# A change to a kernel

A Trainium2 kernel in raw Bass for eight cores. Each change is traced through the code before it is run; then its result is given, and at the end why.

## The inputs

From the reference program:

~~~python
D_MODEL = 2048
BATCH = 2
SEQ = 4096
DEPTH = 1
HEAD_DIM = 128
N_HEADS_DIL = 8
D_DIL = N_HEADS_DIL * HEAD_DIM
DIL_PATTERNS = ((128, 1), (512, 4), (2048, 16))
BLOCK = 128
N_GROUPS_SG = 4
SG_CHUNK = 128
SG_GROUP_DIM = 128
D_SG = N_GROUPS_SG * SG_GROUP_DIM
N_HEADS_MEM = 4
D_MEM_ATTN = N_HEADS_MEM * HEAD_DIM
N_MEM = 256
D_MIX = D_DIL + D_SG + D_MEM_ATTN
D_IN_PROJ = 3 * D_DIL + 2 * D_SG + D_MEM_ATTN
N_BUCKETS = 32
MAX_DISTANCE = 2048
D_FF = -(-(8 * D_MODEL) // (3 * 256)) * 256
DEEPNORM_ALPHA = (2 * DEPTH) ** 0.25
DEEPNORM_BETA = (8 * DEPTH) ** -0.25
LN_EPS = 1e-5
kernel_name = "hybrid_dilated_sgmlp_memxattn_deepnorm_block"
def setup_inputs(seed: int = 0) -> dict:
    key = jax.random.key(seed)
    ks = jax.random.split(key, 20)
    n = jax.random.normal
    f32 = jnp.float32
    return {
        "x": n(ks[0], (BATCH, SEQ, D_MODEL), f32),
        "mem": n(ks[1], (BATCH, N_MEM, D_MODEL), f32),
        "w_in": n(ks[2], (DEPTH, D_MODEL, D_IN_PROJ), f32) * D_MODEL ** -0.5,
        "rel_bias": n(ks[3], (N_BUCKETS, N_HEADS_DIL), f32) * 0.5,
        "sg_ln_g": 1.0 + 0.02 * n(ks[4], (DEPTH, D_SG), f32),
        "sg_ln_b": 0.02 * n(ks[5], (DEPTH, D_SG), f32),
        "w_spatial": n(ks[6], (DEPTH, N_GROUPS_SG, SG_CHUNK, SG_CHUNK), f32) * SG_CHUNK ** -0.5,
        "b_spatial": 1.0 + 0.02 * n(ks[7], (DEPTH, N_GROUPS_SG, SG_CHUNK), f32),
        "w_mem_kv": n(ks[8], (DEPTH, D_MODEL, 2 * D_MEM_ATTN), f32) * D_MODEL ** -0.5,
        "w_out": n(ks[9], (DEPTH, D_MIX, D_MODEL), f32) * (D_MIX ** -0.5 * DEEPNORM_BETA),
        "ln1_g": 1.0 + 0.02 * n(ks[10], (DEPTH, D_MODEL), f32),
        "ln1_b": 0.02 * n(ks[11], (DEPTH, D_MODEL), f32),
        "w_gate": n(ks[12], (DEPTH, D_MODEL, D_FF), f32) * D_MODEL ** -0.5,
        "w_up": n(ks[13], (DEPTH, D_MODEL, D_FF), f32) * D_MODEL ** -0.5,
        "w_down": n(ks[14], (DEPTH, D_FF, D_MODEL), f32) * (D_FF ** -0.5 * DEEPNORM_BETA),
        "ln2_g": 1.0 + 0.02 * n(ks[15], (DEPTH, D_MODEL), f32),
        "ln2_b": 0.02 * n(ks[16], (DEPTH, D_MODEL), f32),
    }
~~~

## The kernel

This version passes the check below. Parts that the changes do not touch are left out, as marked.

~~~python
import contextlib
import math
import numpy as np
import concourse.bass as bass
import concourse.mybir as mybir
from concourse.bass_utils import run_bass_kernel_spmd
F32 = mybir.dt.float32
BF16 = mybir.dt.bfloat16
AF = mybir.ActivationFunctionType
ALU = mybir.AluOpType
K = 1024
NF = 44
ALPHA = float(2.0 ** 0.25)
SCALE = float(128.0 ** -0.5)
LN_EPS = 1e-5
TZROW = 128 * 385 + 128
SBUF_BASE = 16512
GROW = 384
VOWN, VR1H, VR4H, V16A = 0, 1, 2, 3
NVST = 12
KS = [range(0, 1), range(1, 2)] + [range(2 * i, 2 * i + 2) for i in range(1, 7)] + [range(14, 15), range(15, 16)]
KG = [range(4 * i, 4 * i + 4) for i in range(4)]
KA = list(range(8, 16)) + list(range(7))
KB = KA + [7]
MEM_OF = {0: [0, 1], 1: [2], 2: [3], 3: [4], 4: [5], 5: [6], 6: [7], 7: []}
GU_ORDER = [(0, 0), (1, 0), (0, 1), (1, 1)] + [(f, tb) for f in range(2, NF) for tb in range(2)]
DN_ORDER = ([(c, t) for c in range(6) for t in range(8)] + [(6, t) for t in range(4)] + [(7, t) for t in range(4)]
            + [(c, t) for t in range(4, 8) for c in (6, 7)])
OWN_T = list(range(16, 24))
HALO_T = list(range(15, -1, -1))
V_ORDER = [(p, t) for p in range(4) for t in OWN_T] + [(p, t) for p in range(4) for t in HALO_T]
V_SEQ = {pt: n for n, pt in enumerate(V_ORDER)}
def head_units(h):
    units = [("r1", i) for i in range(4)] + [("r4", i) for i in range(4)] + [("r16", i) for i in range(4)]
    for j, i in enumerate(MEM_OF[h]):
        units.insert(6 + 4 * j, ("mem", i))
    return units
def feed_plan(sizes, n):
    left, pos, plan = sum(sizes), 0, []
    ends = [sum(sizes[:g + 1]) for g in range(len(sizes))]
    for i in range(n):
        q = -(-left // (2 * (n - i)))
        slots = []
        for _ in range(2):
            m = min(q, left)
            slots.append((m, [g for g, e in enumerate(ends) if pos < e <= pos + m]))
            pos, left = pos + m, left - m
        plan.append(slots)
    return plan
# ... lines 50 to 69 left out
def cols(t, start, step, n):
    return t[:, start:start + step * (n - 1) + 1:step]
def build_program():
    nc = bass.Bass("TRN2", target_bir_lowering=False)
    def din(name, shape):
        return nc.dram_tensor(name, shape, F32, kind="ExternalInput")
# ... lines 76 to 85 left out
    d_wout = din("wout", [4, 128, 16 * 512])
    d_wgu = din("wgu", [NF, 128, 16 * 256])
    d_wd = din("wd", [8, 128, NF * 256])
# ... lines 89 to 96 left out
    d_ln2g = din("ln2g", [1, 2048])
    d_ln2b = din("ln2b", [1, 2048])
    d_rel = din("rel", [32, 8])
    d_oh = din("oh", [33, 3 * 384])
    d_out = nc.dram_tensor("out", [1024, 2048], F32, kind="ExternalOutput")
    d_g = nc.dram_tensor("gtab", [1, 24 * GROW], F32)
    d_tz = nc.dram_tensor("tz", [1, 24 * TZROW], F32)
    d_vd = nc.dram_tensor("vd", [4, 3072 * 256], BF16)
    d_x1 = nc.dram_tensor("x1d", [1024, 2048], F32)
    d_wob = nc.dram_tensor("wob", [4, 128, 16 * 512], BF16)
    def bcast_rows(handle, n):
        return bass.AP(handle, 0, [[0, 128], [1, n]])
    def piece(handle, i):
        return handle.ap()[i].rearrange("p (k c) -> p k c", c=256)
    def A(name, shape, dt, off):
        return nc.alloc_sbuf_tensor_at(name, shape, dt, offset=SBUF_BASE + int(off))
    xTh = A("xTh", [128, 4, 16, 512], BF16, 0)
    uw = A("uw", [128, 16, 512], BF16, 128 * K)
    xTo = A("xTo", [128, 16, 1024], BF16, 64 * K)
    ocatT = A("ocatT", [128, 16, 1024], BF16, 96 * K)
    ring = [A(f"ring{i}", [128, 16, 256], BF16, (128 + 8 * i) * K) for i in range(4)]
    def headset(b, off):
        return dict(QT=A(f"QT{b}", [128, 1024], BF16, off), Q16=A(f"QS{b}", [128, 16, 64], BF16, off + 2 * K),
                    KN=A(f"KN{b}", [128, 1536], BF16, off + 4 * K), KH=A(f"KH{b}", [128, 16, 128], BF16, off + 7 * K),
                    KO=A(f"KO{b}", [128, 16, 64], BF16, off + 11 * K))
# ... lines 122 to 163 left out
    xb = [A("xb0", [128, 2048], BF16, 152 * K), A("xb1", [128, 2048], BF16, 156 * K)]
    stats_c = A("stats_c", [128, 8, 4, 6], F32, 204 * K)
    mv_c = A("mv_c", [128, 8, 4], F32, 204 * K + 768)
    ln1g = A("ln1g", [128, 2048], F32, 196 * K)
    gu = [A("gu0", [128, 16, 256], BF16, 188 * K), A("gu1", [128, 16, 256], BF16, 180 * K),
          A("gu2", [128, 16, 256], BF16, 172 * K)]
    hTa = A("hTa", [128, 32, 1024], BF16, 0)
    hTb = A("hTb", [128, 12, 1024], BF16, 96 * K)
    sgt = [A("sgt0", [128, 512], F32, 196 * K), A("sgt1", [128, 512], F32, 198 * K)]
    wdb = [A("wdA", [128, NF, 256], BF16, 128 * K), A("wdB", [128, NF, 256], BF16, 150 * K)]
    Y0 = A("Y0", [128, 8, 256], F32, 120 * K)
    Y1 = A("Y1", [128, 4, 8, 256], F32, 64 * K)
    Y5 = A("Y5", [128, 8, 256], F32, 172 * K)
    Yr = [A(f"Yr{i}", [128, 512], F32, (180 + 2 * i if i < 3 else 204) * K) for i in range(4)]
    ln2g = A("ln2g", [128, 2048], F32, 186 * K)
    ln2b = A("ln2b", [128, 2048], F32, 194 * K)
    stats_d = A("stats_d", [128, 8, 8, 6], F32, 202 * K)
    mv_d = A("mv_d", [128, 8, 4], F32, 203 * K + 512)
    def hT_ap(f, cs):
        return hTa[:, f, cs] if f < 32 else hTb[:, f - 32, cs]
    def Yc(c):
        return Y0[:, :, :] if c == 0 else Y1[:, c - 1, :, :] if c < 5 else Y5[:, :, :]
    def Yt(c, t):
        return Yc(c)[:, t, :] if c < 6 else Yr[t % 4][:, (c - 6) * 256:(c - 5) * 256]
    def xtile(k, t):
        if t < 16:
            return xTh[:, t // 4, k, (t % 4) * 128:(t % 4 + 1) * 128]
        return xTo[:, k, (t - 16) * 128:(t - 15) * 128]
    st_of, pt_of, st_prev, pt_prev = unit_buffers()
    qk_plan = {h: feed_plan([16] * 8, len(head_units(h))) for h in range(7)}
    wo_plan = feed_plan([15] * 8, 12)
    def qk_names(h):
        own = [("q", h, 0), ("q", h, 1), ("ko", h, 0), ("ko", h, 1)]
        halo = [("kh", h, tb) for tb in ((3, 2, 1, 0) if h < 7 else (3, 0, 1, 2))]
        return halo + own if h == 7 else own + halo
    def by_dve(name):
        if name[0] == "v":
            return V_SEQ[name[1:]] % 2 == 0
        if name[0] == "km":
            return name[1] % 2 == 0
        if name[0] == "vm":
            return name[2] % 2 == 0
        return name[0] in ("ko", "kh") and name[2] in ((0,) if name[0] == "ko" else (3, 1))
    with contextlib.ExitStack() as st:
        psf = [st.enter_context(nc.psum_tensor(f"psf{i}", [128, 512], F32)) for i in range(8)]
        def sem(name):
            return st.enter_context(nc.semaphore(name))
        full = [sem(f"full{b}") for b in range(8)]
        free = [sem(f"free{b}") for b in range(8)]
# ... lines 213 to 216 left out
        vg_in = [sem(f"vg_in{s}") for s in range(4)]
        mem_in, kvs_in = sem("mem_in"), [sem("kvs_in0"), sem("kvs_in1")]
        g_out, tz_out = sem("g_out"), sem("tz_out")
        vst_out = [sem(f"vst_out{i}") for i in range(NVST)]
        v1_in, v4_in, v16_in = sem("v1_in"), sem("v4_in"), sem("v16_in")
        t1_in, t4_in, t16_in = sem("t1_in"), sem("t4_in"), sem("t16_in")
        wo_in, wob_out = [sem(f"wo_in{c}") for c in range(4)], sem("wob_out")
        xc0_in, xr_in = sem("xc0_in"), [sem(f"xr_in{i}") for i in range(3)]
        x1_out = [sem(f"x1_out{t}") for t in range(8)]
        gu_in, wd_in = [sem(f"gu_in{i}") for i in range(3)], [sem("wd_in0"), sem("wd_in1")]
        y_in, out_done = [sem(f"y_in{c}") for c in range(6)], sem("out_done")
        yr_in, yr_out = [sem(f"yr_in{i}") for i in range(4)], [sem(f"yr_out{i}") for i in range(4)]
        consts = sem("consts")
        sg_var, sg_std, vln_ready, mixed = sem("sg_var"), sem("sg_std"), sem("vln_ready"), sem("mixed")
        t16o_set = sem("t16o_set")
        p_ready = [sem(f"p_ready{i}") for i in range(4)]
        rdm_ready, rden, normed = sem("rdm_ready"), sem("rden"), sem("normed")
        ln1_var, ln1_std, x1_piece, xb_piece = sem("ln1_var"), sem("ln1_std"), sem("x1_piece"), sem("xb_piece")
        ln2_var, ln2_std, y_piece = sem("ln2_var"), sem("ln2_std"), sem("y_piece")
        dve_step, act_step = sem("dve_step"), sem("act_step")
        PS = {}
        def bank(name):
            return psf[PS[name][0]]
        def wait_full(e, name):
            e.wait_ge(full[PS[name][0]], PS[name][1])
        def wait_free(e, name):
            e.wait_ge(free[PS[name][0]], PS[name][1])
        p_nth, p_n = {}, [0] * 4
        for h in range(8):
# ... lines 246 to 250 left out
        with nc.Block() as block:
            @block.tensor
            def _(e):
                def begin(name):
                    n = len(PS)
                    PS[name] = (n % 8, n // 8 + 1)
                    if n >= 8:
                        e.wait_ge(free[n % 8], n // 8)
                    return psf[n % 8]
                GT = [(g, tb) for g in range(4) for tb in range(2)]
                for g, tb in GT:
                    begin(("u", g, tb))
                for s in range(10):
# ... lines 264 to 269 left out
                    else:
                        for g, tb in GT:
                            for k in KS[s]:
                                ins = e.matmul(bank(("u", g, tb))[:, :], lhsT=uw[:, k, g * 128:(g + 1) * 128],
                                               rhs=xTo[:, k, tb * 512:(tb + 1) * 512], start=False, stop=(k == 15))
                            ins.then_inc(full[PS["u", g, tb][0]], 1)
                def group(name, lhs, rhs, width=512, n=16):
                    ps = begin(name)
                    for k in range(n):
                        ins = e.matmul(ps[:, 0:width], lhsT=lhs(k), rhs=rhs(k), start=(k == 0), stop=(k == n - 1))
                    ins.then_inc(full[PS[name][0]], 1)
# ... lines 281 to 292 left out
                def v_group(p, t):
                    group(("v", p, t), lambda k: xtile(k, t), lambda k: ring[p][:, k, :], 256)
                def mix_group(i):
                    g, half = i // 2, i % 2
                    pv = begin(("mix", i))[:, :].rearrange("p (c i) -> p c i", i=128)
                    e.wait_ge(vln_ready, 4 * half + 4)
                    for ch in range(4):
                        ins = e.matmul(pv[:, ch, :], lhsT=vln[:, 4 * half + ch, g * 128:(g + 1) * 128], rhs=wsTm[:, g, :],
                                       start=True, stop=True)
                    ins.then_inc(full[PS["mix", i][0]], 1)
# ... lines 303 to 316 left out
                def halo_values(p):
                    for t in HALO_T:
                        if p == 0 and t % 4 == 3:
                            e.wait_ge(xth_in[t // 4], 32)
                        v_group(p, t)
                def qm_groups(heads, slot, loads):
                    e.wait_ge(ring_in[slot], 16 * loads)
                    for h in heads:
                        for tb in range(2):
                            group(("qm", h, tb), lambda k: ring[slot][:, k, (h % 2) * 128:(h % 2 + 1) * 128],
                                  lambda k: xTo[:, k, tb * 512:(tb + 1) * 512])
# ... lines 328 to 342 left out
                def qk_feed(h):
                    e.wait_ge(ring_in[h % 2], 16 * (h // 2 + (2 if h % 2 == 0 else 3)))
                    sl = ring[h % 2]
                    for name in qk_names(h):
                        c0 = 0 if name[0] == "q" else 128
                        ps = begin(name)
                        for k in range(16):
                            rhs = xTh[:, name[2], k, :] if name[0] == "kh" else xTo[:, k, name[2] * 512:(name[2] + 1) * 512]
                            ins = e.matmul(ps[:, :], lhsT=sl[:, k, c0:c0 + 128], rhs=rhs, start=(k == 0), stop=(k == 15))
                            if k == 15:
                                ins.then_inc(full[PS[name][0]], 1)
                            yield
# ... lines 355 to 368 left out
                def scores(h, kind, i):
                    H = hs[h % 2]
# ... lines 371 to 480 left out
                def wo_mm(c, t, ps, j):
                    k = KB[j]
                    ins = e.matmul(ps[:, :], lhsT=ocatT[:, k, t * 128:(t + 1) * 128], rhs=woc[c][:, k, :],
                                   start=(j == 0), stop=(j == 15))
                    if j == 15:
                        ins.then_inc(full[PS["wo", t, c][0]], 1)
                def transposes(t):
                    e.wait_ge(xb_piece, 3 * t + 3)
                    for half in range(2):
                        pb = begin(("tr", t, half))[:, :].bitcast(BF16)
                        for kk in range(8):
                            k = half * 8 + kk
                            ins = e.transpose(out=pb[:, kk * 128:(kk + 1) * 128], in_=xb[t % 2][:, k * 128:(k + 1) * 128],
                                              identity=identb[:, :])
                        ins.then_inc(full[PS["tr", t, half][0]], 1)
                def wo_c0(t):
                    ps = begin(("wo0b", t))
                    e.matmul(ps[:, :], lhsT=ocatT[:, 7, t * 128:(t + 1) * 128], rhs=woc[0][:, 7, :],
                             start=True, stop=True).then_inc(full[PS["wo0b", t][0]], 1)
                for t in range(8):
                    if t == 0:
# ... lines 502 to 523 left out
                        transposes(t - 2)
                for n, (f, tb) in enumerate(GU_ORDER):
                    if tb == 0:
                        e.wait_ge(gu_in[f % 3], 16 * (f // 3 + 1))
                    if f == 0:
                        for t in range(4 * tb, 4 * tb + 4):
                            wait_free(e, ("tr", t, 1))
                    w = gu[f % 3]
                    group(("gate", f, tb), lambda k: w[:, k, 0:128], lambda k: x1T[:, k, tb * 512:(tb + 1) * 512])
                    if n < 2:
                        transposes(6 + n)
                    group(("up", f, tb), lambda k: w[:, k, 128:256], lambda k: x1T[:, k, tb * 512:(tb + 1) * 512])
                for c, t in DN_ORDER:
                    if t == 0:
                        e.wait_ge(wd_in[c % 2], 64 * (c // 2 + 1))
                    if c == 0 and t % 4 == 0:
                        wait_free(e, ("up", NF - 1, t // 4))
                    group(("dn", c, t), lambda k: hT_ap(k, slice(t * 128, (t + 1) * 128)), lambda k: wdb[c % 2][:, k, :], 256, NF)
            @block.scalar
            def _(e):
                steps = 0
                for g in range(4):
                    for tb in range(2):
                        name = ("u", g, tb)
                        wait_full(e, name)
                        e.activation(out=uT[:, g, tb * 512:(tb + 1) * 512], in_=bank(name)[:, :],
                                     func=AF.Gelu_apprx_tanh).then_inc(free[PS[name][0]], 1)
                for pi in range(2):
                    for t in range(8):
                        name = ("vg", pi, t)
                        wait_full(e, name)
                        e.activation(out=vg[:, t, pi * 256:(pi + 1) * 256], in_=bank(name)[:, 0:256],
                                     func=AF.Gelu_apprx_tanh).then_inc(free[PS[name][0]], 1)
                def v_evac(p, t):
                    n = V_SEQ[p, t]
                    if n % 2 == 0:
                        return
                    name = ("v", p, t)
                    wait_full(e, name)
                    if n >= NVST:
                        e.wait_ge(vst_out[n % NVST], 16 * (n // NVST))
                    e.copy(out=vst[n % NVST][:, :], in_=bank(name)[:, 0:256]).then_inc(free[PS[name][0]], 1)
                for p in range(4):
                    for j, t in enumerate(OWN_T):
# ... lines 568 to 572 left out
                def qm_evacs(heads):
                    for h in heads:
                        for tb in range(2):
                            name = ("qm", h, tb)
                            wait_full(e, name)
                            e.mul(out=ocatT[:, 12 + h, tb * 512:(tb + 1) * 512], in_=bank(name)[:, :],
                                  mul=SCALE).then_inc(free[PS[name][0]], 1)
                for t in HALO_T:
                    v_evac(0, t)
                for h in (1, 3):
                    name = ("km", h)
                    wait_full(e, name)
                    e.copy(out=KmT[:, h, :], in_=bank(name)[:, 0:256]).then_inc(free[PS[name][0]], 1)
                for t in HALO_T:
                    v_evac(1, t)
# ... lines 588 to 600 left out
                def qk_evac(name):
# ... lines 602 to 604 left out
                    H = hs[h % 2]
# ... lines 606 to 617 left out
                def free_probabilities(key):
                    for was in pt_prev[key]:
                        if was is not None:
                            wait_full(e, ("mn", was[2]) if was[1] == "mem" else ("pv",) + was)
# ... lines 622 to 637 left out
                def weighted_evac(h, kind, i):
                    if kind == "mem":
                        wait_full(e, ("md", i))
                        if i >= 1:
                            wait_free(e, ("mn", i - 1))
                        e.activation(out=rdm[:, :], in_=bank(("md", i))[:, :], func=AF.Ln).then_inc(free[PS["md", i][0]], 1)
                        wait_free(e, ("md", i))
                        e.activation(out=rdm[:, :], in_=rdm[:, :], func=AF.Exp, scale=-1.0).then_inc(rdm_ready, 1)
                    elif kind == "r1" and i % 2 == 1:
                        name = ("pv", h, kind, i)
# ... lines 648 to 650 left out
                        e.copy(out=acc[:, :, 256 * i:256 * i + 256],
                               in_=bank(name)[:, :].rearrange("p (a q) -> p a q", a=2)).then_inc(free[PS[name][0]], 1)
                for name in qk_names(0):
                    qk_evac(name)
                for h in range(8):
# ... lines 656 to 667 left out
                    wait_free(e, ("pv", h, "r16", 3))
                    e.activation(out=acc[:, 1, :], in_=acc[:, 1, :], func=AF.Ln).then_inc(act_step, 1)
                    steps += 1
                    e.wait_ge(act_step, steps)
                    e.activation(out=acc[:, 1, :], in_=acc[:, 1, :], func=AF.Exp, scale=-1.0).then_inc(rden, 1)
                def ln1_copies(t):
                    if t >= 2:
                        wait_full(e, ("tr", t - 2, 1))
                    for i, (cs, src) in enumerate(((slice(0, 512), xc0[:, t, :]), (slice(512, 1280), xr[t % 3][:, 0:768]),
                                                   (slice(1280, 2048), xr[t % 3][:, 768:1536]))):
                        e.wait_ge(x1_piece, 3 * t + i + 1)
                        e.copy(out=xb[t % 2][:, cs], in_=src).then_inc(xb_piece, 1)
                def transposed(t):
                    for half in range(2):
                        name = ("tr", t, half)
                        wait_full(e, name)
                        e.copy(out=x1T[:, half * 8:half * 8 + 8, t * 128:(t + 1) * 128],
                               in_=bank(name)[:, :].bitcast(BF16).rearrange("p (k d) -> p k d", d=128)).then_inc(free[PS[name][0]], 1)
                for t in range(8):
                    if t >= 1:
                        ln1_copies(t - 1)
                    e.wait_ge(ln1_var, t + 1)
                    e.sqrt(out=mv_c[:, t, 2:3], in_=mv_c[:, t, 2:3]).then_inc(ln1_std, 1)
                    if t >= 2:
                        transposed(t - 2)
                ln1_copies(7)
                e.wait_ge(x1_piece, 24)
                for n, (f, tb) in enumerate(GU_ORDER):
                    name = ("gate", f, tb)
                    wait_full(e, name)
                    if f >= 1:
                        wait_free(e, ("up", f - 1, tb))
                    e.activation(out=sgt[tb][:, :], in_=bank(name)[:, :], func=AF.Silu).then_inc(free[PS[name][0]], 1)
                    if n < 2:
                        transposed(6 + n)
                for t in range(8):
                    e.wait_ge(ln2_var, t + 1)
                    e.sqrt(out=mv_d[:, t, 2:3], in_=mv_d[:, t, 2:3]).then_inc(ln2_std, 1)
            @block.vector
            def _(e):
                steps = 0
                e.memset(relx[32:33, :], -30000.0).then_inc(dve_step, 1)
                steps += 1
                e.wait_ge(c0_in, 64)
                e.tensor_copy(out=identb[:, :], in_=identf[:, :]).then_inc(consts, 1)
                e.tensor_copy(out=vones[:, :, :], in_=validf[:, :].unsqueeze(2).broadcast_to([128, 4, 128])).then_inc(consts, 1)
                e.wait_ge(dve_step, steps)
                e.tensor_copy(out=relrep[:, :, :], in_=relx[:, :].unsqueeze(1).broadcast_to([33, 16, 8])).then_inc(consts, 1)
                def v_evac(p, t):
                    n = V_SEQ[p, t]
                    if n % 2 == 1:
                        return
                    name = ("v", p, t)
                    wait_full(e, name)
                    if n >= NVST:
                        e.wait_ge(vst_out[n % NVST], 16 * (n // NVST))
                    e.tensor_copy(out=vst[n % NVST][:, :], in_=bank(name)[:, 0:256]).then_inc(free[PS[name][0]], 1)
                for p in range(4):
                    if p == 1:
                        for r in range(3):
                            name = ("rel", r)
                            wait_full(e, name)
                            e.tensor_copy(out=gsb[:, r, :], in_=bank(name)[:, 0:384]).then_inc(free[PS[name][0]], 1)
                    if p == 2:
                        e.wait_ge(c2_in, 48)
                        e.tensor_tensor(out=wsTm[:, :, :], in0=wsTf[:, :, :],
                                        in1=trilf[:, :].unsqueeze(1).broadcast_to([128, 4, 128]),
                                        op=ALU.mult).then_inc(consts, 1)
                    for j, t in enumerate(OWN_T):
                        v_evac(p, t)
                        if p < 2 and j % 2 == 1:
                            c = 4 * p + j // 2
                            mv = mv_b[:, c, :]
                            wait_free(e, ("vg", 0, c))
                            wait_free(e, ("vg", 1, c))
                            e.bn_stats(out=stats_b[:, c, :], in_=vg[:, c, :]).then_inc(dve_step, 1)
                            steps += 1
                            e.wait_ge(dve_step, steps)
                            e.bn_aggr(out=mv[:, 0:2], in_=stats_b[:, c, :]).then_inc(dve_step, 1)
                            steps += 1
                            e.wait_ge(dve_step, steps)
                            e.tensor_scalar_add(out=mv[:, 2:3], in0=mv[:, 1:2], scalar1=LN_EPS).then_inc(sg_var, 1)
                            e.wait_ge(sg_std, c + 1)
                            e.reciprocal(out=mv[:, 2:3], in_=mv[:, 2:3]).then_inc(dve_step, 1)
                            steps += 1
                            e.wait_ge(dve_step, steps)
                            if c == 0:
                                e.wait_ge(c1_in, 32)
                            e.scalar_tensor_tensor(out=vg[:, c, :], in0=vg[:, c, :], scalar=mv[:, 0:1], in1=sgg[:, :],
                                                   op0=ALU.subtract, op1=ALU.mult).then_inc(dve_step, 1)
                            steps += 1
                            e.wait_ge(dve_step, steps)
                            e.scalar_tensor_tensor(out=vln[:, c, :], in0=vg[:, c, :], scalar=mv[:, 2:3], in1=sgb[:, :],
                                                   op0=ALU.mult, op1=ALU.add).then_inc(vln_ready, 1)
                        if p >= 2 and j % 2 == 1:
# ... lines 763 to 769 left out
                            e.tensor_tensor(out=tmpA[:, :, :], in0=bank(name)[:, :].rearrange("p (c i) -> p c i", i=128),
                                            in1=bsbc[:, g, :].unsqueeze(1).broadcast_to([128, 4, 128]),
                                            op=ALU.add).then_inc(free[PS[name][0]], 1)
                            wait_free(e, name)
                            wait_free(e, ("u", g, half))
# ... lines 775 to 794 left out
                def qk_evac(name):
# ... lines 796 to 798 left out
                    H = hs[h % 2]
# ... lines 800 to 810 left out
                def add_bias(h, kind, i):
# ... lines 812 to 837 left out
                    else:
                        T = T1 if kind == "r1" else T4
# ... lines 840 to 876 left out
                def head_norm(h):
                    e.wait_ge(rden, h + 1)
                    e.tensor_tensor(out=ocatT[:, h, :], in0=acc[:, 0, :], in1=acc[:, 1, :], op=ALU.mult).then_inc(normed, 1)
                def wo0_evac(t):
                    name = ("wo0", t)
                    wait_full(e, name)
                    if t == 0:
                        e.wait_ge(xc0_in, 16)
                    e.scalar_tensor_tensor(out=xc0[:, t, :], in0=xc0[:, t, :], scalar=ALPHA, in1=bank(name)[:, :],
                                           op0=ALU.mult, op1=ALU.add).then_inc(free[PS[name][0]], 1)
# ... lines 887 to 908 left out
                def wo0b_evac(t):
                    name = ("wo0b", t)
                    wait_full(e, name)
                    wait_free(e, ("wo0", t))
                    e.tensor_tensor(out=xc0[:, t, :], in0=bank(name)[:, :], in1=xc0[:, t, :],
                                    op=ALU.add).then_inc(free[PS[name][0]], 1)
                    wait_free(e, name)
                    e.bn_stats(out=stats_c[:, t, 0, :], in_=xc0[:, t, :])
                def wo_evac(t, c):
                    name = ("wo", t, c)
                    wait_full(e, name)
                    if c == 1:
                        e.wait_ge(xr_in[t % 3], 16 * (t // 3 + 1))
                    ap = xr[t % 3][:, (c - 1) * 512:c * 512]
                    e.scalar_tensor_tensor(out=ap, in0=ap, scalar=ALPHA, in1=bank(name)[:, :], op0=ALU.mult,
                                           op1=ALU.add).then_inc(free[PS[name][0]], 1)
                    wait_free(e, name)
                    return e.bn_stats(out=stats_c[:, t, c, :], in_=ap)
                def ln1_norm(t, steps):
                    mv = mv_c[:, t, :]
                    e.wait_ge(ln1_std, t + 1)
                    e.reciprocal(out=mv[:, 2:3], in_=mv[:, 2:3]).then_inc(dve_step, 1)
                    steps += 1
                    e.wait_ge(dve_step, steps)
                    if t == 0:
                        e.wait_ge(ln1g_in, 16)
                        e.wait_ge(ln1b_in, 16)
                    for ap, cs in ((xc0[:, t, :], slice(0, 512)), (xr[t % 3][:, 0:768], slice(512, 1280)),
                                   (xr[t % 3][:, 768:1536], slice(1280, 2048))):
                        e.scalar_tensor_tensor(out=ap, in0=ap, scalar=mv[:, 0:1], in1=ln1g[:, cs], op0=ALU.subtract,
                                               op1=ALU.mult).then_inc(dve_step, 1)
                        steps += 1
                        e.wait_ge(dve_step, steps)
                        e.scalar_tensor_tensor(out=ap, in0=ap, scalar=mv[:, 2:3], in1=ln1b[:, cs], op0=ALU.mult,
                                               op1=ALU.add).then_inc(x1_piece, 1)
                    return steps
                for t in range(8):
# ... lines 946 to 948 left out
                        steps = ln1_norm(t - 1, steps)
                    wo_evac(t, 2)
                    wo_evac(t, 3).then_inc(dve_step, 1)
                    steps += 1
                    e.wait_ge(dve_step, steps)
                    e.bn_aggr(out=mv_c[:, t, 0:2], in_=stats_c[:, t, :, :].rearrange("p c s -> p (c s)")).then_inc(dve_step, 1)
                    steps += 1
                    e.wait_ge(dve_step, steps)
                    e.tensor_scalar_add(out=mv_c[:, t, 2:3], in0=mv_c[:, t, 1:2], scalar1=LN_EPS).then_inc(ln1_var, 1)
                steps = ln1_norm(7, steps)
                for f, tb in GU_ORDER:
                    name = ("up", f, tb)
                    wait_full(e, name)
                    wait_free(e, ("gate", f, tb))
                    e.tensor_tensor(out=hT_ap(f, slice(tb * 512, (tb + 1) * 512)), in0=bank(name)[:, :], in1=sgt[tb][:, :],
                                    op=ALU.mult).then_inc(free[PS[name][0]], 1)
                def ln2_norm(t, steps):
                    mv = mv_d[:, t, :]
                    e.wait_ge(ln2_std, t + 1)
                    e.reciprocal(out=mv[:, 2:3], in_=mv[:, 2:3]).then_inc(dve_step, 1)
                    steps += 1
                    e.wait_ge(dve_step, steps)
                    if t == 0:
                        e.wait_ge(ln2_in, 32)
                    for ap, lo, n in ((Y1[:, :, t, :], 256, 4), (Y5[:, t:t + 1, :], 1280, 1), (Y0[:, t:t + 1, :], 0, 1),
                                      (Yr[t % 4][:, :].rearrange("p (c d) -> p c d", d=256), 1536, 2)):
                        g_ap = ln2g[:, lo:lo + 256 * n].rearrange("p (c d) -> p c d", d=256)
                        b_ap = ln2b[:, lo:lo + 256 * n].rearrange("p (c d) -> p c d", d=256)
                        e.scalar_tensor_tensor(out=ap, in0=ap, scalar=mv[:, 0:1], in1=g_ap, op0=ALU.subtract,
                                               op1=ALU.mult).then_inc(dve_step, 1)
                        steps += 1
                        e.wait_ge(dve_step, steps)
                        e.scalar_tensor_tensor(out=ap, in0=ap, scalar=mv[:, 2:3], in1=b_ap, op0=ALU.mult,
                                               op1=ALU.add).then_inc(y_piece, 1)
                    return steps
                for c, t in DN_ORDER:
                    name = ("dn", c, t)
                    ap = Yt(c, t)
                    if c < 6:
                        if t == 0:
# ... lines 989 to 992 left out
                    e.scalar_tensor_tensor(out=ap, in0=ap, scalar=ALPHA, in1=bank(name)[:, 0:256], op0=ALU.mult,
                                           op1=ALU.add).then_inc(free[PS[name][0]], 1)
                    wait_free(e, name)
                    ins = e.bn_stats(out=stats_d[:, t, c, :], in_=ap)
                    if c == 7:
                        ins.then_inc(dve_step, 1)
                        steps += 1
                        e.wait_ge(dve_step, steps)
                        e.bn_aggr(out=mv_d[:, t, 0:2], in_=stats_d[:, t, :, :].rearrange("p c s -> p (c s)")).then_inc(dve_step, 1)
                        steps += 1
                        e.wait_ge(dve_step, steps)
                        e.tensor_scalar_add(out=mv_d[:, t, 2:3], in0=mv_d[:, t, 1:2], scalar1=LN_EPS).then_inc(ln2_var, 1)
                        if t >= 1:
                            steps = ln2_norm(t - 1, steps)
                steps = ln2_norm(7, steps)
            @block.gpsimd
            def _(e):
                def cast(out, in_):
                    return e.dma_start(out=out, in_=in_, max_dma_last_dim=4096)
                xTo_v = d_xTo.ap().rearrange("p (k t) -> p k t", t=1024)
                winu_v = d_winu.ap().rearrange("p (k c) -> p k c", c=512)
                for s in range(10):
                    ks = slice(KS[s][0], KS[s][-1] + 1)
                    cast(uw[:, ks, :], winu_v[:, ks, :]).then_inc(p0_in[s], 16)
                    cast(xTo[:, ks, :], xTo_v[:, ks, :]).then_inc(p0_in[s], 16)
                for s in range(4):
                    ks = slice(KG[s][0], KG[s][-1] + 1)
                    cast(ring[2][:, ks, :], piece(d_winsg, 0)[:, ks, :]).then_inc(vg_in[s], 16)
                cast(ring[3][:, :, :], piece(d_winsg, 1)).then_inc(ring_in[3], 16)
                wait_full(e, ("u", 3, 1))
                cast(ring[0][:, :, :], piece(d_winv, 0)).then_inc(ring_in[0], 16)
                cast(ring[1][:, :, :], piece(d_winv, 1)).then_inc(ring_in[1], 16)
                def load_xTh(tb):
                    v = d_xTh.ap()[tb].rearrange("p (k t) -> p k t", t=512)
                    for i in range(2):
                        cast(xTh[:, tb, 8 * i:8 * i + 8, :], v[:, 8 * i:8 * i + 8, :]).then_inc(xth_in[tb], 16)
                wait_full(e, ("vg", 0, 7))
                cast(ring[2][:, :, :], piece(d_winv, 2)).then_inc(ring_in[2], 16)
                wait_full(e, ("vg", 1, 7))
                cast(ring[3][:, :, :], piece(d_winv, 3)).then_inc(ring_in[3], 16)
                for tb in (3, 2, 1):
                    load_xTh(tb)
# ... lines 1035 to 1038 left out
                wait_full(e, ("mix", 7))
                cast(memTb[:, :, :], d_memT.ap().rearrange("p (k m) -> p k m", m=256)).then_inc(mem_in, 16)
                cast(kvs[0][:, :, :], piece(d_wkv, 0)).then_inc(kvs_in[0], 16)
                cast(kvs[1][:, :, :], piece(d_wkv, 1)).then_inc(kvs_in[1], 16)
                wait_full(e, ("v", 0, 0))
                cast(ring[0][:, :, :], piece(d_winqk, 0)).then_inc(ring_in[0], 16)
                wait_full(e, ("km", 3))
                cast(kvs[0][:, :, :], piece(d_wkv, 2)).then_inc(kvs_in[0], 16)
                cast(kvs[1][:, :, :], piece(d_wkv, 3)).then_inc(kvs_in[1], 16)
                wait_full(e, ("v", 1, 0))
                cast(ring[1][:, :, :], piece(d_winsg, 2)).then_inc(ring_in[1], 16)
                wait_full(e, ("v", 2, 0))
                cast(ring[2][:, :, :], piece(d_winsg, 3)).then_inc(ring_in[2], 16)
                wait_full(e, ("qm", 1, 1))
                cast(ring[1][:, :, :], piece(d_winqk, 1)).then_inc(ring_in[1], 16)
                for h in range(6):
                    if h < 4:
                        cast(d_wob.ap()[h], d_wout.ap()[h]).then_inc(wob_out, 16)
                    wait_full(e, qk_names(h)[-1])
                    cast(ring[h % 2][:, :, :], piece(d_winqk, h + 2)).then_inc(ring_in[h % 2], 16)
                for c in range(4):
                    wait_full(e, ("kh", 7, c) if c < 3 else qk_names(7)[-1])
                    if c == 0:
                        e.wait_ge(wob_out, 64)
                    v = d_wob.ap()[c].rearrange("p (k c) -> p k c", c=512)
                    for i in range(2):
                        e.dma_start(out=woc[c][:, 8 * i:8 * i + 8, :], in_=v[:, 8 * i:8 * i + 8, :]).then_inc(wo_in[c], 16)
                def load_gu(f):
                    cast(gu[f % 3][:, :, :], piece(d_wgu, f)).then_inc(gu_in[f % 3], 16)
                e.wait_ge(normed, 8)
                load_gu(0)
# ... lines 1070 to 1072 left out
                load_gu(2)
                def load_wd(c):
                    v = d_wd.ap()[c].rearrange("p (k c) -> p k c", c=256)
                    for i in range(4):
                        cast(wdb[c % 2][:, 11 * i:11 * i + 11, :], v[:, 11 * i:11 * i + 11, :]).then_inc(wd_in[c % 2], 16)
                for f in range(NF - 3):
                    wait_full(e, ("up", f, 1))
                    load_gu(f + 3)
                    if f in (8, 16):
                        if f == 8:
                            for t in range(8):
                                e.wait_ge(x1_out[t], 32)
                            wait_full(e, ("tr", 7, 1))
                        load_wd(f // 8 - 1)
                for c in range(2, 8):
                    wait_full(e, ("dn", c - 2, 7))
                    load_wd(c)
            @block.sync
            def _(e):
                e.wait_ge(vg_in[3], 16)
                e.dma_start(out=sgg[:, :], in_=bcast_rows(d_sgg, 512)).then_inc(c1_in, 16)
                e.dma_start(out=sgb[:, :], in_=bcast_rows(d_sgb, 512)).then_inc(c1_in, 16)
                e.dma_start(out=relx[0:32, :], in_=d_rel.ap()).then_inc(c0_in, 16)
                e.dma_start(out=ohs[:, :, :], in_=d_oh.ap().rearrange("p (r u) -> p r u", u=384)).then_inc(c0_in, 16)
                e.dma_start(out=identf[:, :], in_=d_ident.ap()).then_inc(c0_in, 16)
                e.dma_start(out=validf[:, :], in_=d_valid.ap()).then_inc(c0_in, 16)
# ... lines 1099 to 1107 left out
                def vsrc(h, tok, dims):
                    return bass.AP(d_vd, ((h // 2) * 3072 + tok) * 256 + (h % 2) * 128, dims)
                def load_V1(h):
                    e.dma_start(out=T1[:, :], in_=bass.AP(d_tz, (3 * h) * TZROW + 127, [[384, 128], [1, 256]])).then_inc(t1_in, 16)
                    e.dma_start(out=Vt[:, 0:9, :], in_=vsrc(h, 1920, [[256, 128], [128 * 256, 9], [1, 128]])).then_inc(v1_in, 16)
                def load_V4(h):
                    e.dma_start(out=T4[:, :], in_=bass.AP(d_tz, (3 * h + 1) * TZROW + 127, [[384, 128], [1, 256]])).then_inc(t4_in, 16)
                    for m in range(3):
                        e.dma_start(out=Vt[:, 9 + 4 * m:13 + 4 * m, :],
                                    in_=vsrc(h, 1536 + 512 * m, [[4 * 256, 128], [256, 4], [1, 128]])).then_inc(v4_in, 16)
                def load_V16(h):
                    off = (3 * h + 2) * TZROW + 127
                    e.dma_start(out=T16h[:, :], in_=bass.AP(d_tz, off + 128, [[384, 128], [1, 64]])).then_inc(t16_in, 16)
                    e.dma_start(out=T16o[0:64, 0:64], in_=bass.AP(d_tz, off, [[384, 64], [1, 64]])).then_inc(t16_in, 16)
                    e.dma_start(out=T16o[64:128, 64:128], in_=bass.AP(d_tz, off, [[384, 64], [1, 64]])).then_inc(t16_in, 16)
                    e.dma_start(out=Vt[:, 21:37, :], in_=vsrc(h, 0, [[16 * 256, 128], [256, 16], [1, 128]])).then_inc(v16_in, 16)
                    for ci in range(2):
                        e.dma_start(out=Vt[64 * ci:64 * ci + 64, 37:45, :],
                                    in_=vsrc(h, 2048 + ci, [[16 * 256, 64], [2 * 256, 8], [1, 128]])).then_inc(v16_in, 16)
# ... lines 1127 to 1146 left out
                def load_xr(t):
                    e.dma_start(out=xr[t % 3][:, :], in_=d_xo.ap()[t * 128:(t + 1) * 128, 512:2048]).then_inc(xr_in[t % 3], 16)
# ... lines 1149 to 1172 left out
                def load_Yr(t):
                    e.dma_start(out=Yr[t % 4][:, :], in_=d_x1.ap()[t * 128:(t + 1) * 128, 1536:2048]).then_inc(yr_in[t % 4], 16)
# ... lines 1175 to 1193 left out
def _tile_k(w):
    kd, c = w.shape
    return np.ascontiguousarray(w.reshape(kd // 128, 128, c).transpose(1, 0, 2)).reshape(128, (kd // 128) * c)
def _t5_bucket(dist):
    d = np.maximum(dist, 1).astype(np.float32)
    large = 16 + (np.log(d / np.float32(16)) / np.float32(math.log(2048 / 16)) * np.float32(16)).astype(np.int32)
    large = np.minimum(large, 31)
    return np.where(dist < 16, dist, large)
_NC_CACHE = {}
# ... lines 1203 to 1246 left out
        lo = 1024 * q - 2048
# ... lines 1248 to 1272 left out
~~~

## The check

Each version is built for the chip and then run in the instruction-level simulator with its race detector on. The run must end, and the outputs must be finite and agree with the reference within bounds. A version can fail by a data race, a semaphore race, a deadlock, NaN or inf, wrong values, a read of memory that it has not written, or a refusal by the build. The simulator fills memory that was never written with NaN and refuses most reads of bytes that still belong to an earlier tile.

## Change 1, to the kernel above

~~~diff
--- before.py
+++ after.py
@@ -23,9 +23,9 @@
 KA = list(range(8, 16)) + list(range(7))
 KB = KA + [7]
 MEM_OF = {0: [0, 1], 1: [2], 2: [3], 3: [4], 4: [5], 5: [6], 6: [7], 7: []}
-GU_ORDER = [(0, 0), (1, 0), (0, 1), (1, 1)] + [(f, tb) for f in range(2, NF) for tb in range(2)]
-DN_ORDER = ([(c, t) for c in range(6) for t in range(8)] + [(6, t) for t in range(4)] + [(7, t) for t in range(4)]
-            + [(c, t) for t in range(4, 8) for c in (6, 7)])
+GU_ORDER = [(f, tb) for tb in range(2) for f in range(3)] + [(f, tb) for f in range(3, NF) for tb in range(2)]
+DN_ORDER = ([(c, t) for c in range(6) for t in range(8)] + [(6, 0)]
+            + [ct for t in range(1, 8) for ct in ((6, t), (7, t - 1))] + [(7, 7)])
 OWN_T = list(range(16, 24))
 HALO_T = list(range(15, -1, -1))
 V_ORDER = [(p, t) for p in range(4) for t in OWN_T] + [(p, t) for p in range(4) for t in HALO_T]
@@ -103,6 +103,7 @@
     d_tz = nc.dram_tensor("tz", [1, 24 * TZROW], F32)
     d_vd = nc.dram_tensor("vd", [4, 3072 * 256], BF16)
     d_x1 = nc.dram_tensor("x1d", [1024, 2048], F32)
+    d_wdb = nc.dram_tensor("wdb", [128, NF * 256], BF16)
     d_wob = nc.dram_tensor("wob", [4, 128, 16 * 512], BF16)
     def bcast_rows(handle, n):
         return bass.AP(handle, 0, [[0, 128], [1, n]])
@@ -170,6 +171,7 @@
     hTa = A("hTa", [128, 32, 1024], BF16, 0)
     hTb = A("hTb", [128, 12, 1024], BF16, 96 * K)
     sgt = [A("sgt0", [128, 512], F32, 196 * K), A("sgt1", [128, 512], F32, 198 * K)]
+    sge = [A("sge0", [128, 512], F32, 32 * K), A("sge1", [128, 512], F32, 34 * K)]
     wdb = [A("wdA", [128, NF, 256], BF16, 128 * K), A("wdB", [128, NF, 256], BF16, 150 * K)]
     Y0 = A("Y0", [128, 8, 256], F32, 120 * K)
     Y1 = A("Y1", [128, 4, 8, 256], F32, 64 * K)
@@ -179,10 +181,15 @@
     ln2b = A("ln2b", [128, 2048], F32, 194 * K)
     stats_d = A("stats_d", [128, 8, 8, 6], F32, 202 * K)
     mv_d = A("mv_d", [128, 8, 4], F32, 203 * K + 512)
+    def sg_of(n):
+        return (sge if n < 6 else sgt)[n % 2]
     def hT_ap(f, cs):
         return hTa[:, f, cs] if f < 32 else hTb[:, f - 32, cs]
     def Yc(c):
         return Y0[:, :, :] if c == 0 else Y1[:, c - 1, :, :] if c < 5 else Y5[:, :, :]
+    def y_pieces(t):
+        return ((Y1[:, :, t, :], 256, 4), (Y5[:, t:t + 1, :], 1280, 1), (Y0[:, t:t + 1, :], 0, 1),
+                (Yr[t % 4][:, :].rearrange("p (c d) -> p c d", d=256), 1536, 2))
     def Yt(c, t):
         return Yc(c)[:, t, :] if c < 6 else Yr[t % 4][:, (c - 6) * 256:(c - 5) * 256]
     def xtile(k, t):
@@ -223,6 +230,7 @@
         wo_in, wob_out = [sem(f"wo_in{c}") for c in range(4)], sem("wob_out")
         xc0_in, xr_in = sem("xc0_in"), [sem(f"xr_in{i}") for i in range(3)]
         x1_out = [sem(f"x1_out{t}") for t in range(8)]
+        wdb_out, wd7_in = sem("wdb_out"), [sem(f"wd7_in{i}") for i in range(4)]
         gu_in, wd_in = [sem(f"gu_in{i}") for i in range(3)], [sem("wd_in0"), sem("wd_in1")]
         y_in, out_done = [sem(f"y_in{c}") for c in range(6)], sem("out_done")
         yr_in, yr_out = [sem(f"yr_in{i}") for i in range(4)], [sem(f"yr_out{i}") for i in range(4)]
@@ -530,15 +538,23 @@
                             wait_free(e, ("tr", t, 1))
                     w = gu[f % 3]
                     group(("gate", f, tb), lambda k: w[:, k, 0:128], lambda k: x1T[:, k, tb * 512:(tb + 1) * 512])
-                    if n < 2:
-                        transposes(6 + n)
+                    if n == 1:
+                        transposes(6)
                     group(("up", f, tb), lambda k: w[:, k, 128:256], lambda k: x1T[:, k, tb * 512:(tb + 1) * 512])
+                    if n == 2:
+                        transposes(7)
                 for c, t in DN_ORDER:
-                    if t == 0:
+                    if t == 0 and c < 7:
                         e.wait_ge(wd_in[c % 2], 64 * (c // 2 + 1))
                     if c == 0 and t % 4 == 0:
                         wait_free(e, ("up", NF - 1, t // 4))
-                    group(("dn", c, t), lambda k: hT_ap(k, slice(t * 128, (t + 1) * 128)), lambda k: wdb[c % 2][:, k, :], 256, NF)
+                    ps = begin(("dn", c, t))
+                    for k in range(NF):
+                        if (c, t) == (7, 0) and k % 11 == 0:
+                            e.wait_ge(wd7_in[k // 11], 16)
+                        ins = e.matmul(ps[:, 0:256], lhsT=hT_ap(k, slice(t * 128, (t + 1) * 128)), rhs=wdb[c % 2][:, k, :],
+                                       start=(k == 0), stop=(k == NF - 1))
+                    ins.then_inc(full[PS["dn", c, t][0]], 1)
             @block.scalar
             def _(e):
                 steps = 0
@@ -690,16 +706,19 @@
                     e.sqrt(out=mv_c[:, t, 2:3], in_=mv_c[:, t, 2:3]).then_inc(ln1_std, 1)
                     if t >= 2:
                         transposed(t - 2)
-                ln1_copies(7)
-                e.wait_ge(x1_piece, 24)
                 for n, (f, tb) in enumerate(GU_ORDER):
                     name = ("gate", f, tb)
                     wait_full(e, name)
-                    if f >= 1:
-                        wait_free(e, ("up", f - 1, tb))
-                    e.activation(out=sgt[tb][:, :], in_=bank(name)[:, :], func=AF.Silu).then_inc(free[PS[name][0]], 1)
-                    if n < 2:
-                        transposed(6 + n)
+                    if n >= 2:
+                        wait_free(e, ("up",) + GU_ORDER[n - 2])
+                    if n == 6:
+                        e.wait_ge(x1_piece, 24)
+                    e.activation(out=sg_of(n)[:, :], in_=bank(name)[:, :], func=AF.Silu).then_inc(free[PS[name][0]], 1)
+                    if n == 1:
+                        transposed(6)
+                    if n == 2:
+                        ln1_copies(7)
+                        transposed(7)
                 for t in range(8):
                     e.wait_ge(ln2_var, t + 1)
                     e.sqrt(out=mv_d[:, t, 2:3], in_=mv_d[:, t, 2:3]).then_inc(ln2_std, 1)
@@ -728,7 +747,6 @@
                             name = ("rel", r)
                             wait_full(e, name)
                             e.tensor_copy(out=gsb[:, r, :], in_=bank(name)[:, 0:384]).then_inc(free[PS[name][0]], 1)
-                    if p == 2:
                         e.wait_ge(c2_in, 48)
                         e.tensor_tensor(out=wsTm[:, :, :], in0=wsTf[:, :, :],
                                         in1=trilf[:, :].unsqueeze(1).broadcast_to([128, 4, 128]),
@@ -955,27 +973,27 @@
                     steps += 1
                     e.wait_ge(dve_step, steps)
                     e.tensor_scalar_add(out=mv_c[:, t, 2:3], in0=mv_c[:, t, 1:2], scalar1=LN_EPS).then_inc(ln1_var, 1)
-                steps = ln1_norm(7, steps)
-                for f, tb in GU_ORDER:
+                for n, (f, tb) in enumerate(GU_ORDER):
+                    if n == 1:
+                        steps = ln1_norm(7, steps)
                     name = ("up", f, tb)
                     wait_full(e, name)
                     wait_free(e, ("gate", f, tb))
-                    e.tensor_tensor(out=hT_ap(f, slice(tb * 512, (tb + 1) * 512)), in0=bank(name)[:, :], in1=sgt[tb][:, :],
+                    e.tensor_tensor(out=hT_ap(f, slice(tb * 512, (tb + 1) * 512)), in0=bank(name)[:, :], in1=sg_of(n)[:, :],
                                     op=ALU.mult).then_inc(free[PS[name][0]], 1)
                 def ln2_norm(t, steps):
                     mv = mv_d[:, t, :]
-                    e.wait_ge(ln2_std, t + 1)
-                    e.reciprocal(out=mv[:, 2:3], in_=mv[:, 2:3]).then_inc(dve_step, 1)
-                    steps += 1
-                    e.wait_ge(dve_step, steps)
                     if t == 0:
                         e.wait_ge(ln2_in, 32)
-                    for ap, lo, n in ((Y1[:, :, t, :], 256, 4), (Y5[:, t:t + 1, :], 1280, 1), (Y0[:, t:t + 1, :], 0, 1),
-                                      (Yr[t % 4][:, :].rearrange("p (c d) -> p c d", d=256), 1536, 2)):
+                    for i, (ap, lo, n) in enumerate(y_pieces(t)):
                         g_ap = ln2g[:, lo:lo + 256 * n].rearrange("p (c d) -> p c d", d=256)
                         b_ap = ln2b[:, lo:lo + 256 * n].rearrange("p (c d) -> p c d", d=256)
                         e.scalar_tensor_tensor(out=ap, in0=ap, scalar=mv[:, 0:1], in1=g_ap, op0=ALU.subtract,
                                                op1=ALU.mult).then_inc(dve_step, 1)
+                        if i == 0:
+                            e.wait_ge(ln2_std, t + 1)
+                            e.reciprocal(out=mv[:, 2:3], in_=mv[:, 2:3]).then_inc(dve_step, 1)
+                            steps += 1
                         steps += 1
                         e.wait_ge(dve_step, steps)
                         e.scalar_tensor_tensor(out=ap, in0=ap, scalar=mv[:, 2:3], in1=b_ap, op0=ALU.mult,
@@ -1002,9 +1020,7 @@
                         steps += 1
                         e.wait_ge(dve_step, steps)
                         e.tensor_scalar_add(out=mv_d[:, t, 2:3], in0=mv_d[:, t, 1:2], scalar1=LN_EPS).then_inc(ln2_var, 1)
-                        if t >= 1:
-                            steps = ln2_norm(t - 1, steps)
-                steps = ln2_norm(7, steps)
+                        steps = ln2_norm(t, steps)
             @block.gpsimd
             def _(e):
                 def cast(out, in_):
@@ -1052,9 +1068,9 @@
                 wait_full(e, ("qm", 1, 1))
                 cast(ring[1][:, :, :], piece(d_winqk, 1)).then_inc(ring_in[1], 16)
                 for h in range(6):
-                    if h < 4:
-                        cast(d_wob.ap()[h], d_wout.ap()[h]).then_inc(wob_out, 16)
                     wait_full(e, qk_names(h)[-1])
+                    if 1 <= h < 5:
+                        cast(d_wob.ap()[h - 1], d_wout.ap()[h - 1]).then_inc(wob_out, 16)
                     cast(ring[h % 2][:, :, :], piece(d_winqk, h + 2)).then_inc(ring_in[h % 2], 16)
                 for c in range(4):
                     wait_full(e, ("kh", 7, c) if c < 3 else qk_names(7)[-1])
@@ -1086,7 +1102,14 @@
                         load_wd(f // 8 - 1)
                 for c in range(2, 8):
                     wait_full(e, ("dn", c - 2, 7))
-                    load_wd(c)
+                    if c < 7:
+                        load_wd(c)
+                    if c == 4:
+                        cast(d_wdb.ap(), d_wd.ap()[7]).then_inc(wdb_out, 16)
+                e.wait_ge(wdb_out, 16)
+                for i in range(4):
+                    e.dma_start(out=wdb[1][:, 11 * i:11 * i + 11, :],
+                                in_=d_wdb.ap().rearrange("p (k c) -> p k c", c=256)[:, 11 * i:11 * i + 11, :]).then_inc(wd7_in[i], 16)
             @block.sync
             def _(e):
                 e.wait_ge(vg_in[3], 16)
~~~

### Trace

1. The hunks, in order.
   - `GU_ORDER` becomes (0,0),(1,0),(2,0),(0,1),(1,1),(2,1),(3,0),(3,1)… `DN_ORDER`'s tail becomes (6,0),(6,1),(7,0),(6,2),(7,1)…(6,7),(7,6),(7,7).
   - A DRAM tensor `d_wdb`, buffers `sge0/1` at 32K and 34K, helpers `sg_of` and `y_pieces`, and semaphores `wdb_out` and `wd7_in[4]` are added.
   - PE: `transposes(6)` moves to n=1, `transposes(7)` to after the n=2 up group. Group (7,0) waits per quarter.
   - ACT: `ln1_copies(7)` and the `x1_piece` wait move into the gate loop.
   - DVE: the `wsTm` multiply moves from p=2 to p=1, `ln1_norm(7)` to n=1. `ln2_norm` is reordered and runs for t at once.
   - GpSimd: the wob casts move later, and wd piece 7 goes through `d_wdb`.

2. Gate/up order against the three `gu` slots. PE waits on `gu_in[f % 3]` only at tb=0: n=0,1,2 need 16 on slots 0,1,2, and n=6 (f=3) needs 32 on slot 0. `load_gu(3)` follows `wait_full(e, ("up", 0, 1))`, reached at n=3, when both tb groups of f=0 are done. f=4 follows (1,1) at n=4, f=5 follows (2,1) at n=5. At f=40, `load_gu(43)` follows (40,1). No slot is overwritten early. `gu2` is now needed at n=2 rather than n=4. The waits before `load_gu(2)` (1070 to 1072) are left out, so whether they need a late event cannot be read.

3. Can PE, ACT and DVE stop each other around the moved transposes? Let m be the bank index of gate(0,0). The sequence is g00 m, u00 m+1, g10 m+2, tr6 m+3 and m+4, u10 m+5, g20 m+6, u20 m+7, tr7 m+8 and m+9, g01 m+10.
   - tr6 needs `xb_piece` 21, given by `ln1_copies(6)` at ACT's t=7 trip, before the gate loop.
   - ACT at n=1 runs Silu, then `transposed(6)`. PE issues tr6 directly after g10.
   - ACT at n=2 waits for up(0,0) free (DVE n=0), runs Silu, then `ln1_copies(7)`, which needs `x1_piece` 24.
   - DVE gives that in `ln1_norm(7)` at n=1, before waiting for up(1,0). It needs `ln1_std` 8, already issued by ACT.
   - tr7 waits for `xb_piece` 24; its banks need g00 and u00 freed, both earlier events.
   - g01 waits for tr(4..7,1) free; ACT frees tr7 in its n=2 trip, and g01's bank was freed by g10's Silu.
   - u01 at m+11 needs tr6 half 0 freed, done at ACT n=1.
   The chain always points backwards.

4. x1T and xb hazards. Gates n=0..2 read columns 0..511, covered by the tr(0..3,1) waits. `transposed(7)` writes columns 896..1023, not those being read. `ln1_copies(7)` overwrites `xb1` after `wait_full(e, ("tr", 5, 1))`, still in the function. No overlap.

5. Is 32K to 36K free when Silu n=0 writes `sge0`? That is in the old xTh range, and xTh tb=2 starts at 32K. The woc loads wait for `("kh", 7, c)`, which fits woc[c] taking that range, though the woc allocation is left out. Its readers are wo matmuls issued before gate(0,0). The Trainium skill's TensorE page says MATMULs start and complete in program order, so gate's full count covers them. A printed neighbour uses the same ordering: DVE writes hT f=0 at byte 0 after up(0,0).

6. Reuse inside sge. n=0,2,4 use sge0; n=1,3,5 use sge1. ACT's `wait_free(e, ("up",) + GU_ORDER[n - 2])` follows DVE's read of the same buffer. DVE reads `sg_of(n)` after gate free. hTa f=16 is bytes 32K to 34K and f=17 is 34K to 36K, written by DVE far after n=5. sgt0 starts at n=6, after `x1_piece` 24, so ln1g at 196K is no longer read; n=7 follows on the same engine. In the steady part n-2 is (f-1,tb), as before.

7. DVE's n=0 product now precedes `ln1_norm(7)`. It writes hT f=0, bytes 0 to 1K. The known ln1 operands are ln1g at 196K, mv_c at 204K + 768 and tiles whose offsets are left out; woc[0] seems to hold byte 0. Nothing printed overlaps.

8. `wsTm` moved. The lines sit in the p=1 body after the rel copies, and the `c2_in` 48 wait moved with them. The `consts` increments keep their order, 1, 2, 3, then 4. Could the c2 load be waiting for something DVE does later? Its issue lines are in 1099 to 1107, left out; the rel copies, the likely upstream, still precede it.

9. wob casts. h=1..4 cast pieces 0..3: four times 16 is 64, the value of `e.wait_ge(wob_out, 64)`. All still come before the woc loads.

10. wd piece 7. At c=4, GpSimd casts fp32 to bf16 DRAM to DRAM; the skill gives casts to SWDGE, and this is the gpsimd queue. Shapes are [128, 11264] on both sides. How `max_dma_last_dim=4096` cuts 11264 is builder behaviour not shown; 2816 divides it, and the pre-existing wob row of 8192 is also longer than 4096. For c=7 the `wait_full(e, ("dn", 5, 7))` remains, so wdB is no longer read. `wdb_out` 16 means the scratch has landed. Four DMAs cover 44 k-rows, each with its own semaphore, and PE waits at k=0, 11, 22, 33. Later c=7 groups follow on PE. Group (6,0) needs `wd_in[0]` 256: loads 0,2,4,6 give 4×64. Closed.

11. `DN_ORDER` against the four Yr slots. DVE at (6,4) needs slot 0 reloaded, hence tile 0 stored. Tile 0 is normed right after (7,0), before (6,2). At (6,7), tile 3 was normed after (7,3), three entries earlier than (7,6). The wait at 989 to 992 and sync's loop are left out, but `y_piece` still counts 4 per tile in tile order.

12. `ln2_norm` rewritten. Piece 0 subtracts mean mv[0:1], ordered by the `dve_step` wait after `bn_aggr`. Then `ln2_std` t+1 is waited, reciprocal increments `dve_step`, and `steps` rises by two for two increments. The wait precedes the multiply, so neither operand is stale. ACT's sqrt needs only `ln2_var`, given beforehand. The piece tuples are unchanged. For tile 7 the call falls inside the loop, so the removed trailing call loses nothing. `bn_stats` at c=6 precedes the c=7 increment on VectorE's strict FIFO.

13. Weighing. No printed line shows a cycle, unordered access or miscount. The riskiest new access is the `sge0` write at 32K, closed by gate(0,0)'s full count behind all wo matmuls. Residual doubt lies in hidden lines: the waits before `load_gu(2)`, the c2 load, and the cast's splitting. The forecast is a pass.

Verdict before the run: it passes the check (chance of passing: 79 in 100).

### Result

The version passed the check. It also gave the right result on a Trainium2 chip.

## Why change 1 passed

A near version read memory that it had not written, or went out of bounds:

~~~text
RuntimeError: Attempt to read data for sbuf tensor ln1g_125 (id: 88) accessed memory that's potentially conflicting with
  - sgt0_131 (line 113, 
~~~

From that version to this one:

~~~diff
--- before.py
+++ after.py
@@ -172,4 +172,5 @@
     hTb = A("hTb", [128, 12, 1024], BF16, 96 * K)
     sgt = [A("sgt0", [128, 512], F32, 196 * K), A("sgt1", [128, 512], F32, 198 * K)]
+    sge = [A("sge0", [128, 512], F32, 32 * K), A("sge1", [128, 512], F32, 34 * K)]
     wdb = [A("wdA", [128, NF, 256], BF16, 128 * K), A("wdB", [128, NF, 256], BF16, 150 * K)]
     Y0 = A("Y0", [128, 8, 256], F32, 120 * K)
@@ -181,4 +182,6 @@
     stats_d = A("stats_d", [128, 8, 8, 6], F32, 202 * K)
     mv_d = A("mv_d", [128, 8, 4], F32, 203 * K + 512)
+    def sg_of(n):
+        return (sge if n < 6 else sgt)[n % 2]
     def hT_ap(f, cs):
         return hTa[:, f, cs] if f < 32 else hTb[:, f - 32, cs]
@@ -709,5 +712,7 @@
                     if n >= 2:
                         wait_free(e, ("up",) + GU_ORDER[n - 2])
-                    e.activation(out=sgt[n % 2][:, :], in_=bank(name)[:, :], func=AF.Silu).then_inc(free[PS[name][0]], 1)
+                    if n == 6:
+                        e.wait_ge(x1_piece, 24)
+                    e.activation(out=sg_of(n)[:, :], in_=bank(name)[:, :], func=AF.Silu).then_inc(free[PS[name][0]], 1)
                     if n == 1:
                         transposed(6)
@@ -975,5 +980,5 @@
                     wait_full(e, name)
                     wait_free(e, ("gate", f, tb))
-                    e.tensor_tensor(out=hT_ap(f, slice(tb * 512, (tb + 1) * 512)), in0=bank(name)[:, :], in1=sgt[n % 2][:, :],
+                    e.tensor_tensor(out=hT_ap(f, slice(tb * 512, (tb + 1) * 512)), in0=bank(name)[:, :], in1=sg_of(n)[:, :],
                                     op=ALU.mult).then_inc(free[PS[name][0]], 1)
                 def ln2_norm(t, steps):
~~~

The change moves `steps = ln1_norm(7, steps)` into the DVE gate loop at `n == 1`, so layer-norm reads of `ln1g` now come after the first gate product. `ln1g` lies at 196 K for 8 KiB, and `sgt0` (196 K) and `sgt1` (198 K) lie inside it.

In the near version ACT wrote `sgt[n % 2]` from n = 0. DVE passes `wait_free(e, ("gate", f, tb))` at n = 0 only after that Silu, and only then reaches `ln1_norm(7)`. So the write into `ln1g`'s columns 0 to 511 always precedes the read. The message names that pair: a read of `ln1g_125` that conflicts with `sgt0_131`.

The passing version sends n = 0 to 5 to `sge` at 32 K and 34 K through `sg_of(n)`, on both ACT and DVE. `sgt` starts at n = 6, after `e.wait_ge(x1_piece, 24)`: three pieces for each of eight tiles, all given after the `ln1g` reads. `ln1_copies(7)` at n = 2 already waits for 24, so that wait repeats an order already present; the move to `sge` is what matters.

The rule comes from the message and the printed offsets. Before this change `ln1_norm(7)` and ACT's wait for 24 stood ahead of both gate loops.

The trace in hindsight. Step 6 decided it: `sgt0` starts at n = 6 "after `x1_piece` 24, so ln1g at 196K is no longer read". Step 13 ranked the `sge0` write riskiest instead; the near run shows the `ln1g` overlap as the sharper risk.

One false statement, step 11: (7,3) is "three entries earlier than (7,6)". The order is (7,3), (6,5), (7,4), (6,6), (7,5), (6,7), (7,6), so it is six earlier, and five before (6,7).

Steps resting on left-out lines or guesses: 2 (waits before `load_gu(2)`), 5 and 7 (`woc` and other offsets), 8 (the c2 load), 10 (cast splitting), 11 (`Yr` reload). The pass, in the simulator and on the chip, shows none of these broke this version.

To carry over. When a consumer is moved later past a producer's loop, compare the byte ranges of the buffers the loop writes with everything the moved code still reads, and check that the first write into shared bytes waits for the last such read.
